# A change to a kernel

A Trainium2 kernel in raw Bass. Each change is traced through the code before it is run; then its result is given, and at the end why.

## The inputs

From the reference program:

~~~python
D_MODEL = 2048
BATCH = 1
SEQ = 256
DEPTH = 2
CHUNK = 64
N_MIXERS = 2
Q_BLOCK = 128
MLA_HEADS = 16
QK_NOPE = 128
QK_ROPE = 64
V_HEAD = 128
Q_LORA = 512
KV_LORA = 512
ROPE_THETA = 10000.0
MLA_QK = QK_NOPE + QK_ROPE
MLA_WIDTH = MLA_HEADS * V_HEAD
MLA_IN = Q_LORA + KV_LORA + QK_ROPE + MLA_WIDTH
ML_HEADS = 8
ML_QK = 128
ML_V = 256
ML_QK_WIDTH = ML_HEADS * ML_QK
ML_WIDTH = ML_HEADS * ML_V
CONV_W = 4
ML_IN = 2 * ML_QK_WIDTH + 2 * ML_WIDTH + 2 * ML_HEADS + ML_WIDTH
ALPHA = (2 * DEPTH) ** 0.25
BETA = (8 * DEPTH) ** -0.25
EPS = 1e-6
N_A_LAYERS = DEPTH // 2
N_B_LAYERS = DEPTH - N_A_LAYERS
HG_KDIM = 128
HG_HEADS = D_MODEL // HG_KDIM
HG_VDIM = D_MODEL // HG_HEADS
HG_FDIM = HG_HEADS * HG_KDIM
HG_BLOCK = CHUNK // 4
FOX_HDIM = 128
FOX_HEADS = D_MODEL // FOX_HDIM
FORGET_BIAS_INIT = 2.0
_drawn_inputs = setup_inputs
def setup_inputs(seed=0):
    out = dict(first_inputs(seed))
    for name, value in second_inputs(seed + 1).items():
        if name != "x":
            out[name + "_2"] = value
    return out
def setup_inputs(seed=0):
    import zlib
    import numpy as np
    out = dict(_drawn_inputs(seed))
    spreads = {}
    factors = {'mla_q_norm': 8.0,
     'mla_kv_norm': 8.0,
     'ml_conv_b': 3.538,
     'ml_head_norm': 8.0,
     'a_out_norm_w_2': 4.509,
     'kv_norm_w_2': 4.888,
     'kv_f_bias_2': 2.694,
     'k_norm_w_2': 8.0,
     'b_norm_w_2': 4.725,
     'b_q_norm_w_2': 8.0,
     'b_out_norm_w_2': 6.076}
    for name, (base, spread) in spreads.items():
        noise = np.random.default_rng([zlib.crc32(name.encode()), seed]).standard_normal(out[name].shape)
        drawn = base * np.exp(spread * noise) if base else spread * noise
        out[name] = __import__('jax').numpy.asarray(drawn.astype(out[name].dtype))
    for name, factor in factors.items():
        out[name] = (out[name] * factor).astype(out[name].dtype)
    return out
~~~

## The kernel

This version passes the check below. Parts that the changes do not touch are left out, as marked.

~~~python
from contextlib import ExitStack
import numpy as np
import concourse.bass as bass
from concourse import mybir
F32 = mybir.dt.float32
F32R = mybir.dt.float32r
I32 = mybir.dt.int32
U8 = mybir.dt.uint8
ALU = mybir.AluOpType
ACT = mybir.ActivationFunctionType
AX = mybir.AxisListType.X
P = 128
# ... lines 13 to 33 left out
class Own:
# ... lines 35 to 37 left out
    def mark(self, ins):
        ins.then_inc(self.sem, 1)
        self.n += 1
    def sync(self):
        self.eng.wait_ge(self.sem, self.n + self.it * self.per)
    def then(self, ins):
        self.mark(ins)
# ... lines 45 to 52 left out
def build(nc, a, out):
    with ExitStack() as ctx:
        sb = lambda name, shape, dt=F32: ctx.enter_context(nc.sbuf_tensor(name, shape, dt))
        sem = lambda name: ctx.enter_context(nc.semaphore(name))
# ... lines 57 to 79 left out
        ps = ctx.enter_context(nc.psum_tensor("ps", [P, 4, COLS], F32))
# ... lines 81 to 104 left out
        pool_own, act_own, dve_own = sem("pool_own"), sem("act_own"), sem("dve_own")
# ... lines 106 to 110 left out
        tr_pe = sem("tr_pe")
        tr_tmp = sem("tr_tmp")
        tr_hi, tr_lo = sem("tr_hi"), sem("tr_lo")
# ... lines 114 to 164 left out
        phase("l0_out", out_tiles("mla_w_out"), 1)
# ... lines 166 to 187 left out
        def query_parts(raw, split):
            r = raw.rearrange("p k (h d) -> p k h d", d=QH)
            s_ = [split[:, :, 0:2 * NOPE], split[:, :, 2 * NOPE:]]
            s_ = [v.rearrange("p k (h d) -> p k h d", h=2) for v in s_]
            return [(r[:, :, :, 0:NOPE], s_[0]), (r[:, :, :, NOPE:], s_[1])]
        def high(act, name, p, it=0):
# ... lines 194 to 199 left out
            if by_features(name, k):
                for raw, split in query_parts(unit_of(wraw, n, RAW, w), unit_of(whi, n, SPLIT, w)):
                    m = nc.scalar.activation(split, raw, ACT.Copy)
# ... lines 203 to 205 left out
        def low(dve, name, p, it=0):
# ... lines 207 to 210 left out
            if by_features(name, k):
                his = query_parts(unit_of(wraw, n, RAW, w), unit_of(whi, n, SPLIT, w))
                los = query_parts(unit_of(wraw, n, RAW, w), unit_of(wlo, n, SPLIT, w))
                for (raw, hi), (_, lo) in zip(his, los):
                    m = nc.vector.tensor_tensor(lo, raw, hi.bitcast(F32), ALU.subtract)
# ... lines 216 to 219 left out
        def products(pe, name, p, src, it=0, blocks=(0, 1), ahead=lambda k: None):
# ... lines 221 to 227 left out
            if w <= NARROW:
                for j in range(KT):
                    ahead(j)
                    o = acc[0:w, tt % 2, 0, 0:T]
                    hi, lo, kk = src(k, j)
# ... lines 233 to 235 left out
                    m = nc.tensor.matmul(o, wh, lo[:, kk, :], start=False, stop=j == kt - 1)
                m.then_inc(w_used, 1)
                return
            if by_features(name, k):
                parts = [(0, q, n), (2, q, n)] + ([(1, 0, n - 1), (1, q, n)] if q else [])
                for i, k0, unit in parts:
                    o = acc[:, tt % 2, i // 2, i % 2 * T:i % 2 * T + T]
                    for j in range(KU):
                        hi, lo, kk = src(k, k0 + j)
# ... lines 245 to 247 left out
                        m = nc.tensor.matmul(o, wh, lo[:, kk, :], start=False, stop=k0 + j == kt - 1)
# ... lines 249 to 251 left out
            if keys_values(name, k):
                for h, k0, unit in [(0, q, n)] + ([(1, 0, n - 1), (1, q, n)] if q else []):
                    o, ov = acc[:, tt % 2, 0, h * T:(h + 1) * T], acc[:, tt % 2, 1, h * T:(h + 1) * T]
                    o3 = ov.rearrange("p (h d) -> p h d", h=2)
                    for j in range(KU):
                        hi, lo, kk = src(k, k0 + j)
# ... lines 258 to 262 left out
                        nc.tensor.matmul(o, wh, lo[:, kk, :], start=False, stop=end)
                        xh, xl = [v[:, kk, h * P:(h + 1) * P] for v in (hi, lo)]
# ... lines 265 to 271 left out
            for j in range(KU):
                for b in blocks:
                    o = acc[:, tt % 2, b, 0:w]
                    hi, lo, kk = src(k, q + j)
                    xh, xl = hi[:, kk, b * P:(b + 1) * P], lo[:, kk, b * P:(b + 1) * P]
# ... lines 277 to 285 left out
        def first_products(pe, name, src, turned):
            for b in range(TB):
                for p in range(SPLIT):
                    if p % 2 == 0:
                        pe.wait_ge(tr_lo, turned - 8 + 4 * b + p // 2 + 1)
# ... lines 291 to 320 left out
        def length(name):
            return units(PHD[name][1])
        def late(name, at):
            return min(at + LAG, length(name) - 1)
        def step(eng, split, evac, name, p, it=0, prev=None):
            split(eng, name, p, it)
# ... lines 327 to 339 left out
        def turn_pe(pe, cnt, srcs, backwards=False):
            c = cnt.n
            if c >= 4:
                pe.wait_ge(tr_lo, c - 3)
            for j, s in enumerate(srcs):
                o = ps[:, c % 4, j * P:(j + 1) * P]
                m = nc.tensor.transpose(reverse(o) if backwards else o, s, ident[:])
            m.then_inc(tr_pe, 1)
            cnt.n += 1
        def turn_act(act, cnt, dst, weighted):
            c = cnt.n
            if weighted:
                act.wait_ge(tr_tmp, cnt.w + 1)
                src = tmpT[:, cnt.w % 2, :].rearrange("p (k t) -> p k t", t=P)
                cnt.w += 1
            else:
                act.wait_ge(tr_pe, c + 1)
                src = ps[:, c % 4, :].rearrange("p (k t) -> p k t", t=P)
            nc.scalar.activation(dst, src, ACT.Copy).then_inc(tr_hi, 1)
            cnt.n += 1
        def turn_dve(dve, cnt, dst_hi, dst_lo, col=None):
            c = cnt.n
            bank = ps[:, c % 4, :].rearrange("p (k t) -> p k t", t=P)
            if col is not None:
                dve.wait_ge(tr_pe, c + 1)
                src = tmpT[:, cnt.w % 2, :].rearrange("p (k t) -> p k t", t=P)
                nc.vector.tensor_tensor(src, bank, col.unsqueeze(2).to_broadcast([P, 4, P]),
                                        ALU.mult).then_inc(tr_tmp, 1)
                cnt.w += 1
            else:
                src = bank
            dve.wait_ge(tr_hi, c + 1)
            nc.vector.tensor_tensor(dst_lo, src, dst_hi.bitcast(F32), ALU.subtract).then_inc(tr_lo, 1)
            cnt.n += 1
        def ln_cols(n, q, j):
            k = 4 * q + j
            return colC[:, 16 * n + k:16 * n + k + 1], colC[:, 32 + 16 * n + k:33 + 16 * n + k]
        def ta_bank(hl, b, q):
            return TA[hl][:, 4 * q:4 * q + 4, b * P:(b + 1) * P]
        def ln_slot(q):
# ... lines 380 to 385 stand in the diff
            t = ln_slot(q)
            for j in range(4):
                w, s = ln_cols(n, q, j)
# ... lines 389 to 398 stand in the diff
        def ln_affine_dve(dve, cnt, n, c, q):
            dve.wait_ge(tr_pe, c + 1)
            dve.wait_ge(tr_lo, c - 1)
            t = ln_slot(q)
            for j in range(4):
                w, s = ln_cols(n, q, j)
                m = nc.vector.tensor_scalar(t[:, j * P:(j + 1) * P], ps[:, c % 4, j * P:(j + 1) * P], w, s,
                                            ALU.mult, ALU.add)
            m.then_inc(tr_tmp, 1)
            cnt.w += 1
        def ln_lo(dve, cnt, b, q):
            dve.wait_ge(tr_hi, cnt.n + 1)
            nc.vector.tensor_tensor(ta_bank(1, b, q), ln_turned(q),
                                    ta_bank(0, b, q).bitcast(F32), ALU.subtract).then_inc(tr_lo, 1)
            cnt.n += 1
        A = Carve()
        lat = A(2 * TB * LORA)
        cq = lat.rearrange("p (b n) -> p b n", b=TB)
        ez, og0 = [v.rearrange("p (b n) -> p b n", b=TB) for v in (lat[:, 0:1024], lat[:, 1024:2048])]
        krT = A(T)
        qw = [A(3 * T), A(3 * T)]
        qT0 = [v[:, 0:2 * T].rearrange("p (h t) -> p h t", t=T) for v in qw]
        qraw = [v[:, 2 * T:] for v in qw]
        krf = qw[1][0:ROPE, 2 * T:]
        kvw = [A(4 * T) for _ in range(2)]
        kT0 = [v[:, 0:2 * T].rearrange("p (h t) -> p h t", t=T) for v in kvw]
        v0 = [v[:, 2 * T:].rearrange("p (b n) -> p b n", b=TB) for v in kvw]
        zw = [A(TB, 512) for _ in range(4)]
        early = Carve()
        early.at = A.at - 2048
        stage_rows, posi, angle, invf = early(3, P), early(T).bitcast(I32), early(4, T), early(32)
        freq, sign = early(2)[:, 0:1], early(2)[:, 0:1]
        cosT, sinT, rt = A(T), A(T), A(2, T)
        qrT0 = A(2, T)
        sS, sPT = A(2, 384), A(2, 384)
        A = Carve()
        A.at = 4 * D
        hn = A(TB, D)
        lnw, lnb = arena[:, 0:D], arena[:, D:2 * D]
        def sems(layer, names):
            return {n: sem(f"l{layer}_{n}") for n in names.split()}
# ... lines 440 to 445 left out
        class Heads:
            def __init__(self, l, scale, mask, qk, v, S, PT):
                self.l, self.scale, self.mask, self.qk, self.v, self.S, self.PT = l, scale, mask, qk, v, S, PT
# ... lines 449 to 458 left out
            def mask_max(self, dve, own, g, hh):
# ... lines 460 to 464 left out
                nc.vector.scalar_tensor_tensor(s, ps[:, w, 0:384], self.scale, self.mask[:], ALU.mult,
                                               ALU.add).then_inc(self.l["msk"], 1)
# ... lines 467 to 470 left out
            def weights(self, act, g, hh):
# ... lines 472 to 476 left out
                for b in range(TB):
                    v = s[:, 0:P] if b == 0 else s[:, P:384]
                    nc.scalar.activation(v, v, ACT.Exp, bias=sm[:, 2 * w + b:2 * w + b + 1],
# ... lines 480 to 529 left out
            s = int(name[3])
            z = Z_FIRST[s + 1] - Z_FIRST[s]
            if k < z:
                return zw[Z_FIRST[s] + k][:, b, :]
            pr = (k - z) // 2
            if (k - z) % 2 == 0:
                return qw[pr][:, 0:2 * T] if b == 0 else qraw[pr]
            return kvw[pr][:, b * 2 * T:(b + 1) * 2 * T]
        RES = {"l0_out": 0, "l1_out": 1, "l2_out": 2, "l3_out": 3}
        def DST(name, k, b, it, eng):
            return [dst_l0, dst_l1, dst_l2, dst_l3][int(name[1])](name, k, b, it)
        def FREE(eng, name, k, it):
            [free_l0, free_l1, free_l2, free_l3][int(name[1])](eng, name, k, it)
        def free_l0(eng, name, k, it):
            if name == "l0_in":
                return
            s = int(name[3])
            z = Z_FIRST[s + 1] - Z_FIRST[s]
            if k < z:
                eng.wait_ge(l0["lat_sq"], 4)
                eng.wait_ge(rope_ok, 2)
                return
            pr = (k - z) // 2
            if (k - z) % 2 == 0:
                eng.wait_ge(l0["kr_T"], 2)
                if s > 0:
                    eng.wait_ge(l0["sc"], 2 * (2 * s + pr) - 2)
                    eng.wait_ge(l0["rope"], 2 * (2 * s + pr) - 2)
            else:
                if 4 * s + 2 * pr - 2 > 0:
                    eng.wait_ge(l0["pv"], 4 * s + 2 * pr - 2)
        def z_landed(eng, s):
            at = max(i for i in range(4) if Z_FIRST[i] <= s < Z_FIRST[i + 1])
            landed(eng, f"l0_{at}", s - Z_FIRST[at])
        def l0_tile(s, pr, kind):
            return Z_FIRST[s + 1] - Z_FIRST[s] + 2 * pr + kind
        def spread(n, nu, first=0):
            return [first + i * (nu - first) // n for i in range(n)]
        L0_STAGES = 11
        L0_PHASES = ["l0_0", "l0_1", "l0_2", "l0_3", "l0_out"]
        def l0_at(name):
            return spread(L0_STAGES, 12 if name == "l0_out" else length(name))
        def l0_late(s):
            return [at + LAG for at in l0_at(L0_PHASES[s + 1])]
        A = Carve()
        ow, zw1 = A(TB, 4 * MV), A(TB, COLS)
        arg = A(2, 384)
        A.at = 2 * D
        qkw1 = A(2 * TB * COLS)
        qkw = [v.rearrange("p (b n) -> p b n", b=TB) for v in (qkw1[:, 0:1024], qkw1[:, 1024:2048])]
        hq = qkw1.rearrange("p (b h n) -> p b h n", b=TB, h=4)
        VW = MV + 2
        vw = A(TB, 4, VW)
        PAD = 4
        cin = A(4, PAD + T)
        qkT = A(8 * T)
        qT1, kT1 = [v.rearrange("p (h t) -> p h t", t=T) for v in (qkT[:, 0:4 * T], qkT[:, 4 * T:])]
        esc = A(4 * T)
        gt = qkT[0:16, 6 * T:7 * T]
        negM = TBf[0][:, KT - 1, :]
        acol, emcol = A(TB, 8), A(TB, 8)
        last = A(6 * T)
        grow = last[0:8, :].rearrange("p (a t) -> p a t", t=T)
        wst = last[:, 0:384]
        def l1_at(s, k):
            return ("l1_1", k) if s else ("l1_0", k - 1) if k else ("l1_g", 0)
        def l1_tile(name, k):
            return (1, k) if name == "l1_1" else (0, k + 1) if name == "l1_0" else (0, 0)
        L1_GATES = ("l1_g", 1)
        l1 = sems(1, "g_in g_pe g_row g_e g_m g_pe2 g_col q_pe q_c y_ok y_e q_r sc arg ex sel st nm "
                     "den h ssq var rs og ge z_ok pads")
        def dst_l1(name, k, b, it):
            if (name, k) == L1_GATES:
                return gt[:, b * P:(b + 1) * P]
            s, k = l1_tile(name, k)
            if k < 2:
                return qkw[k][:, b, :]
            if k < 4:
                return vw[:, b, 2 * (k - 2):2 * (k - 2) + 2, 0:MV]
            if k < 6:
                return ow[:, b, (k - 4) * COLS:(k - 3) * COLS]
            return zw1[:, b, :]
        def free_l1(eng, name, k, it):
# ... lines 613 to 623 left out
            elif k < 6:
                if s > 0:
                    eng.wait_ge(tr_pe, L1_TURNS[s][k - 4])
# ... lines 627 to 658 left out
        l2 = sems(2, "tq tf qT nf lf kx kt ge gs dg at df ee op lv sel pv sq ss v rs on og ogp tmp hi lo back rev masks")
# ... lines 660 to 691 left out
        l3 = sems(3, "r_dg r_row f_row f_e f_ok kss qss oss ksq kv_ krs kn kt kT qsq qv qrs qn qt qT sc msk mx ex pt ptc pv o "
                     "ge gs sq v rs on og ogp tmp hi lo")
# ... lines 694 to 759 left out
        def _(pool):
# ... lines 761 to 764 left out
            own.mark(nc.gpsimd.memset(eps_col, EPS))
            own.mark(nc.gpsimd.memset(ones[:], 1.0))
# ... lines 767 to 769 left out
            for i in range(32):
                f = float(np.float32(THETA) ** (-np.float32(2 * i) / np.float32(ROPE)))
                own.mark(nc.gpsimd.memset(invf[:, i:i + 1], f))
            own.sync()
            for part in (slice(0, P), slice(T, 384)):
                own.mark(nc.gpsimd.memset(mask[0:64, part.start + 64:part.stop], NEG))
# ... lines 776 to 803 left out
            own.mark(nc.gpsimd.memset(cin[:, :, 0:PAD], 0.0))
            own.mark(nc.gpsimd.memset(mask[:], 0.0))
            own.mark(nc.gpsimd.memset(vw[:, :, :, MV:VW], 1.0))
# ... lines 807 to 832 left out
        def _(act):
# ... lines 834 to 843 left out
            def rstd(v, lnv, r):
                own.then(nc.scalar.activation(lnv, v, ACT.Ln))
                return nc.scalar.activation(r, lnv, ACT.Exp, scale=-0.5)
            def evac(name, k, it=0):
# ... lines 848 to 850 left out
                if name in SCALED:
                    tile_done(act, name, k, it)
                    act.wait_ge(nrm_a, SCALED[name])
                    nc.scalar.activation(DST(name, k, 0, it, act), result(name, k, 0, P), ACT.Copy,
                                         scale=nrm[:, 0, 2:3]).then_inc(out_b0, 1)
                    return
                evac_act(act, name, k, DST(name, k, 0, it, act), it)
            def ln_rstd(n, b):
                act.wait_ge(nrm_v, 2 * n + b + 1)
                own.then(nc.scalar.activation(nrm[:, b, 1:2], mv[:, b, 1:2], ACT.Ln, bias=eps_col))
                nc.scalar.activation(nrm[:, b, 2:3], nrm[:, b, 1:2], ACT.Exp, scale=-0.5).then_inc(nrm_a, 1)
# ... lines 862 to 885 left out
            def ln_params(layer):
                act.wait_ge(tr_lo, turn.n)
                act.dma_start(lnw, a["ln_w"][layer:layer + 1, :].to_broadcast([P, D])).then_inc(lnp_in, 16)
                act.dma_start(lnb, a["ln_b"][layer:layer + 1, :].to_broadcast([P, D])).then_inc(lnp_in, 16)
            def l0_side(s, p, at):
                def z_exp():
# ... lines 892 to 894 left out
                    act.wait_ge(tr_pe, turn.n)
                    own.then(nc.scalar.activation(ez, zw[s], ACT.Exp, scale=-1.0))
                    own.then(nc.scalar.activation(ez, ez, ACT.Ln, bias=1.0))
                    nc.scalar.activation(ez, ez, ACT.Exp, scale=-1.0).then_inc(l0["z_e"], 1)
# ... lines 899 to 901 left out
                if p == at[0]:
                    z_exp()
                if p == at[2]:
                    mla.weights(act, s, 0)
                    mla.weights(act, s, 1)
                if p == at[3]:
                    mla.copy(act, s, 0)
                if p == at[4]:
                    mla.copy(act, s, 1)
                if p == at[6]:
                    mla.weights(act, s, 2)
                    mla.weights(act, s, 3)
                if p == at[7]:
                    mla.copy(act, s, 2)
                if p == at[8]:
                    mla.copy(act, s, 3)
                if p == at[10]:
                    back()
            for p in range(length("l0_0")):
                step(act, high, evac, "l0_0", p, 0, ("l0_in", 0))
                if p == 1:
                    latents()
                if p == 2:
                    latents2()
                if 3 <= p < 7:
                    latents3(p - 3)
            for s in range(1, 5):
                name = L0_PHASES[s]
                for p in range(length(name)):
                    step(act, high, evac, name, p, 0, (L0_PHASES[s - 1], 0))
                    if s >= 2:
                        l0_side(s - 2, p + length(L0_PHASES[s - 1]), l0_late(s - 2))
                    l0_side(s - 1, p, l0_late(s - 1))
                    if name == "l0_out" and p == 22:
                        ln_params(0)
            def ln_change(n, name):
                c = turn.n
                affine = lambda b, q: ln_affine_act(act, own, n, c + 4 * b + q, q)
                hi = lambda b, q: ln_hi(act, own, turn, b, q)
                split = lambda p: step(act, high, evac, name, p)
# ... lines 942 to 949 stand in the diff
                hi(0, 2)
                ln_rstd(n, 1)
                affine(0, 3)
                hi(0, 3)
                affine(1, 0)
                hi(1, 0)
                affine(1, 2)
                hi(1, 1)
                split(4)
                hi(1, 2)
                affine(1, 3)
                hi(1, 3)
            ln_change(0, "l1_g")
            for p in range(SPLIT + 1, length("l1_g")):
                step(act, high, evac, "l1_g", p)
            def gates_b():
                act.wait_ge(l1["g_row"], 2)
                own.then(nc.scalar.activation(grow[:, 5, :], grow[:, 5, :], ACT.Exp))
                nc.scalar.activation(grow[:, 5, :], grow[:, 5, :], ACT.Ln, bias=1.0).then_inc(l1["g_e"], 1)
            def gates_c():
                act.wait_ge(l1["g_pe2"], 1)
                act.wait_ge(l1["g_col"], 1)
                nc.scalar.activation(emcol, ps[:, 3, 16:32].rearrange("p (b h) -> p b h", b=TB), ACT.Exp,
                                     scale=-1.0).then_inc(l1["g_col"], 1)
            def window_in(s, j):
                n = 2 * s + j
                act.wait_ge(l1["q_pe"], n + 1)
                if n > 0:
                    act.wait_ge(l1["y_ok"], 4 * n)
                act.wait_ge(l1["pads"], 2)
                nc.scalar.activation(cin[:, :, PAD:], ps2(0).rearrange("p (h t) -> p h t", t=T),
                                     ACT.Copy).then_inc(l1["q_c"], 1)
            def conv_sigmoid(s, j):
                n = 2 * s + j
                act.wait_ge(l1["y_ok"], 4 * n + 4)
                y = (qT1, kT1)[j].rearrange("p h t -> p (h t)")
                if s > 0:
                    act.wait_ge(l1["z_ok"], 4 * s)
                if n > 0:
                    act.wait_ge(l1["q_r"], n)
                own.then(nc.scalar.activation(esc, y, ACT.Exp, scale=-1.0))
                own.then(nc.scalar.activation(esc, esc, ACT.Ln, bias=1.0))
                nc.scalar.activation(esc, esc, ACT.Exp, scale=-1.0).then_inc(l1["y_e"], 1)
# ... lines 993 to 995 left out
            def cell(s, c):
                act.wait_ge(l1["den"], c + 1)
                for b in range(TB):
# ... lines 999 to 1001 left out
                    nc.scalar.activation(hq[:, b, c % 4, :], ps[:, 2 + b, 0:MV], ACT.Copy, scale=r).then_inc(l1["h"], 1)
# ... lines 1003 to 1010 left out
            def gate_exp(s, j, b):
# ... lines 1012 to 1015 left out
                own.mark(nc.scalar.activation(esc[:, 0:COLS], ow[:, b, j * COLS:(j + 1) * COLS], ACT.Exp, scale=-1.0))
                own.then(nc.scalar.activation(esc[:, COLS:], zw1[:, b, :], ACT.Exp, scale=-1.0))
                own.then(nc.scalar.activation(esc, esc, ACT.Ln, bias=1.0))
                nc.scalar.activation(esc, esc, ACT.Exp, scale=-1.0).then_inc(l1["ge"], 1)
# ... lines 1020 to 1062 left out
            def stream_scale(b):
                act.wait_ge(tr_src, 2 + b + 1)
                own.then(nc.scalar.activation(hn[:, b, :], x_res[:, b, :], ACT.Square, accum_out=nrm[:, b, 3:4]))
                own.then(nc.scalar.activation(nrm[:, b, 1:2], nrm[:, b, 3:4], ACT.Ln, scale=1.0 / D, bias=eps_col))
                nc.scalar.activation(nrm[:, b, 2:3], nrm[:, b, 1:2], ACT.Exp, scale=-0.5).then_inc(nrm_a, 1)
            def l2_side(g, u):
# ... lines 1069 to 1071 left out
                def forget():
# ... lines 1073 to 1075 left out
                    nc.scalar.activation(dT[:, 0, :], dT[:, 0, :], ACT.Ln, bias=1.0).then_inc(l2["lf"], 1)
                def gate():
# ... lines 1078 to 1080 left out
                    nc.scalar.activation(e, gw2.rearrange("p b n -> p (b n)"), ACT.Exp, scale=-1.0).then_inc(l2["ge"], 1)
                    act.wait_ge(l2["ge"], 1 + 3 * g)
                    nc.scalar.activation(e, e, ACT.Ln, bias=1.0).then_inc(l2["ge"], 1)
                    act.wait_ge(l2["ge"], 2 + 3 * g)
                    nc.scalar.activation(e, e, ACT.Exp, scale=-1.0).then_inc(l2["ge"], 1)
# ... lines 1086 to 1091 left out
                def decays(j):
# ... lines 1093 to 1097 left out
                    for c in (0, 1):
                        nc.scalar.activation(d[:, :, c, :], d[:, :, c, :], ACT.Exp,
                                             scale=1.0 if c and j else -1.0).then_inc(l2["ee"], 1)
                def norm():
# ... lines 1102 to 1108 left out
                    nc.scalar.activation(sm[:, 48:56], sm[:, 40:48], ACT.Exp, scale=-0.5).then_inc(l2["rs"], 1)
# ... lines 1110 to 1156 left out
            def forget():
# ... lines 1158 to 1160 left out
                nc.scalar.activation(frow[:, 1, :], frow[:, 1, :], ACT.Ln, bias=1.0).then_inc(l3["f_e"], 1)
            def squares(done, src):
                nc.scalar.activation(ps2(2), src.rearrange("p b n -> p (b n)"), ACT.Square).then_inc(done, 1)
            def inverse_root(v, rs, g):
# ... lines 1165 to 1167 left out
                nc.scalar.activation(sm[:, 48:56], sm[:, 40:48], ACT.Exp, scale=-0.5).then_inc(rs, 1)
            def kv_side(g, p):
# ... lines 1170 to 1173 left out
                def keys():
                    act.wait_ge(l3["kt"], g + 1)
                    act.wait_ge(l3["f_ok"], 2)
                    nc.scalar.activation(kT3[:, group(0, g), :].rearrange("p h t -> p (h t)"), ps2(0), ACT.Copy,
                                         scale=colB[:, 80:81]).then_inc(l3["kT"], 1)
# ... lines 1179 to 1196 left out
            def q_side(g, u):
# ... lines 1198 to 1202 left out
                def turned():
                    act.wait_ge(l3["qt"], g + 1)
                    nc.scalar.activation(qT3.rearrange("p h t -> p (h t)"), ps2(0), ACT.Copy,
                                         scale=sm[:, 56:57]).then_inc(l3["qT"], 1)
# ... lines 1207 to 1211 left out
                def gate(b):
# ... lines 1213 to 1217 left out
                    nc.scalar.activation(e, gw3[:, b, :], ACT.Exp, scale=-1.0).then_inc(l3["ge"], 1)
                    act.wait_ge(l3["ge"], 3 * (2 * g + b) + 1)
                    nc.scalar.activation(e, e, ACT.Ln, bias=1.0).then_inc(l3["ge"], 1)
                    act.wait_ge(l3["ge"], 3 * (2 * g + b) + 2)
                    nc.scalar.activation(e, e, ACT.Exp, scale=-1.0).then_inc(l3["ge"], 1)
# ... lines 1223 to 1265 left out
        def _(dve):
            own = Own(dve, dve_own)
            turn = Turn()
            def constants():
# ... lines 1270 to 1276 left out
                for c in (colC[:, 16:32], colC[:, 48:64]):
                    own.mark(nc.vector.tensor_tensor(c, c, colB[:, 0:16], ALU.mult))
                own.mark(nc.vector.tensor_tensor(pick[:], ident[:, 0:16], ident[:, 32:48], ALU.add))
# ... lines 1280 to 1283 left out
            def angles(j):
                arg, k, r = angle[:, 0, :], angle[:, 1, :], angle[:, 2 + j, :]
                if j == 0:
# ... lines 1287 to 1290 left out
                    own.then(nc.vector.tensor_reduce(freq, k[:, 0:P], AX, ALU.add))
                    own.then(nc.vector.tensor_copy(arg, posi))
                    own.then(nc.vector.tensor_scalar(arg, arg, freq, None, ALU.mult))
                own.then(nc.vector.tensor_scalar(k, arg, float(1 / two_pi), 0.25 * j, ALU.mult, ALU.add))
                own.then(nc.vector.tensor_scalar(k, k, magic, None, ALU.add))
                own.then(nc.vector.tensor_scalar(k, k, -magic, None, ALU.add))
                own.then(nc.vector.scalar_tensor_tensor(r, k, -c1, arg, ALU.mult, ALU.add))
                own.then(nc.vector.scalar_tensor_tensor(r, k, -c2, r, ALU.mult, ALU.add))
                own.then(nc.vector.scalar_tensor_tensor(r, k, -c3, r, ALU.mult, ALU.add))
                if j:
                    own.then(nc.vector.tensor_scalar(r, r, float(np.pi / 2), None, ALU.add))
# ... lines 1302 to 1315 left out
            def last_residual(name, b):
# ... lines 1317 to 1321 left out
                nc.vector.scalar_tensor_tensor(x_res[:, b, 3 * COLS:], x_res[:, b, 3 * COLS:],
                                               ALPHA if RES[name] < 2 else 1.0, acc[:, n % 2, b, :],
                                               ALU.mult, ALU.add).then_inc((out_b0, out_b1)[b], 1)
# ... lines 1325 to 1327 left out
            def residual(name, k):
                al = ALPHA if RES[name] < 2 else 1.0
                c = slice(k * COLS, (k + 1) * COLS)
                for b, done in enumerate((out_b0, out_b1)):
# ... lines 1332 to 1335 left out
                    if name == "l3_out" and k == 3 and b == 1:
                        for h in range(2):
                            v = x_res[:, b, k * COLS + h * T:k * COLS + (h + 1) * T]
                            nc.vector.scalar_tensor_tensor(v, v, al, acc[:, (TILE[name] + k) % 2, b, h * T:(h + 1) * T],
                                                           ALU.mult, ALU.add).then_inc(done, 1)
                        continue
                    nc.vector.scalar_tensor_tensor(x_res[:, b, c], x_res[:, b, c], al,
                                                   acc[:, (TILE[name] + k) % 2, b, :],
                                                   ALU.mult, ALU.add).then_inc(done, 1)
# ... lines 1345 to 1371 left out
            def statistics(n):
                dve.wait_ge(x_done, 8 * (n + 1))
                for b in range(TB):
                    own.mark(nc.vector.bn_aggr(mv[:, b, :], bstat[:, b, :, :].rearrange("p k s -> p (k s)")))
# ... lines 1376 to 1386 left out
            def ln_stream(n, i):
# ... lines 1388 to 1393 left out
                if i > 0:
                    own.sync()
                    b, c = piece(i - 1)
                    m = nc.vector.tensor_tensor(x_res[:, b, c], x_res[:, b, c], lnb[:, c], ALU.add)
                    if i % half == 0:
                        m.then_inc(tr_src, 1)
                if i < len(pieces):
                    b, c = piece(i)
                    own.mark(nc.vector.tensor_tensor(x_res[:, b, c], x_res[:, b, c], lnw[:, c], ALU.mult))
# ... lines 1403 to 1410 left out
            def rotate(x, rows):
                own.mark(nc.vector.tensor_tensor(rt[0:rows, 0, :], x, cosT[0:rows, :], ALU.mult))
                for r in range(0, rows, ROPE):
                    u, w = slice(r, r + 32), slice(r + 32, r + 64)
                    own.mark(nc.vector.tensor_tensor(rt[u, 1, :], x[w, :], sinT[w, :], ALU.mult))
                    own.mark(nc.vector.tensor_tensor(rt[w, 1, :], x[u, :], sinT[u, :], ALU.mult))
                own.sync()
            def key_part():
# ... lines 1419 to 1421 left out
                for h in range(2):
                    nc.vector.tensor_tensor(krT[h * ROPE:(h + 1) * ROPE, :], rt[0:ROPE, 0, :], rt[0:ROPE, 1, :],
                                            ALU.add).then_inc(l0["kr_T"], 1)
# ... lines 1425 to 1435 left out
            def l0_side(s, p, at):
                name = f"l0_{s}"
                def rope(pr):
# ... lines 1439 to 1445 left out
                    for h in range(2):
                        o = slice(h * ROPE, (h + 1) * ROPE)
                        nc.vector.tensor_tensor(qrT0[o, h, :], rt[o, 0, :], rt[o, 1, :],
                                                ALU.add).then_inc(l0["rope"], 1)
# ... lines 1450 to 1471 left out
                    out_(0)
                if p == at[5]:
                    out_(1)
                if p == at[6]:
                    mla.mask_max(dve, own, s, 2)
                    mla.mask_max(dve, own, s, 3)
                if p == at[8]:
                    out_(2)
                if p == at[9]:
                    out_(3)
                if p == at[10]:
                    back()
            for p in range(length("l0_0")):
                step(dve, low, evac, "l0_0", p, 0, ("l0_in", 0))
                if p == 1:
                    dve.wait_ge(l0["lat_sq"], 4)
                    nc.vector.tensor_scalar(sm[:, SMALL + 4:SMALL + 8], sm[:, SMALL:SMALL + 4], 1.0 / LORA, EPS,
                                            ALU.mult, ALU.add).then_inc(l0["lat_v"], 1)
                if p == 2:
                    latents2()
                if 3 <= p < 7:
                    latents3(p - 3)
                if p == 7:
                    key_part()
            for s in range(1, 5):
                name = L0_PHASES[s]
                for p in range(length(name)):
                    step(dve, low, evac, name, p, 0, (L0_PHASES[s - 1], 0))
                    if s >= 2:
                        l0_side(s - 2, p + length(L0_PHASES[s - 1]), l0_late(s - 2))
                    l0_side(s - 1, p, l0_late(s - 1))
            def ln_change(n, done, name):
                c = turn.n
                affine = lambda b, q: ln_affine_dve(dve, turn, n, c + 4 * b + q, q)
                lo = lambda b, q: ln_lo(dve, turn, b, q)
                split = lambda p: step(dve, low, evac, name, p)
                last_residual(done, 0)
                ln_stats(n, done, 0)
# ... lines 1510 to 1516 stand in the diff
                ln_stats(n, done, 1)
                lo(0, 1)
                split(2)
                ln_scale(n, 1, 0, 1)
                lo(0, 2)
                split(3)
                ln_scale(n, 1, 1, 4)
                lo(0, 3)
                lo(1, 0)
                affine(1, 1)
                lo(1, 1)
                lo(1, 2)
                split(4)
                lo(1, 3)
            ln_change(0, "l0_out", "l1_g")
            for p in range(SPLIT + 1, length("l1_g")):
                step(dve, low, evac, "l1_g", p)
                for i in {6: (0,), 7: (1,), 8: (2, 3)}.get(p, ()):
                    ln_stream(0, i)
            def gates_a():
                landed(dve, *L1_GATES)
                nc.vector.tensor_scalar(gt, gt, gbias[:, 0:1], None, ALU.add).then_inc(l1["g_in"], 1)
            def gates_b():
                dve.wait_ge(l1["g_pe"], 1)
                f = ps[0:8, 2, T:2 * T]
                own.then(nc.vector.tensor_copy(grow[:, 1, :], f))
                nc.vector.scalar_tensor_tensor(grow[:, 5, :], grow[:, 1, :], -1.0, grow[:, 1, :], ALU.mult,
                                               ALU.min).then_inc(l1["g_row"], 1)
                nc.vector.tensor_copy(grow[:, 0, :], ps[0:8, 2, 0:T]).then_inc(l1["g_row"], 1)
                own.mark(nc.vector.tensor_scalar(grow[:, 1, :], grow[:, 1, :], 0.0, None, ALU.min))
            def gates_b2():
                own.sync()
                dve.wait_ge(l1["g_e"], 1)
                dve.wait_ge(l1["g_row"], 2)
                own.then(nc.vector.tensor_tensor(grow[:, 1, :], grow[:, 1, :], grow[:, 5, :], ALU.subtract))
                own.then(nc.vector.tensor_tensor_scan(grow[:, 2, :], ones[0:8, 0:T], grow[:, 1, :], 0.0, ALU.mult,
                                                      ALU.add))
                own.mark(nc.vector.tensor_tensor(grow[:, 3, :], grow[:, 0, :], grow[:, 2, :], ALU.subtract))
            def gates_b3():
                own.sync()
                own.then(nc.vector.tensor_tensor_scan(grow[:, 4, :], grow[:, 3, :], grow[:, 3, :], 0.0, ALU.max,
                                                      ALU.max))
                nc.vector.tensor_tensor(grow[:, 5, :], grow[:, 2, :], grow[:, 4, :], ALU.add).then_inc(l1["g_m"], 1)
                own.mark(nc.vector.tensor_scalar(grow[:, 4, :], grow[:, 4, :], -1.0, None, ALU.mult))
# ... lines 1561 to 1570 left out
            def conv(s, j, heads):
# ... lines 1572 to 1578 left out
                for h in heads:
                    own.mark(nc.vector.tensor_scalar(y[:, h, :], cin[:, h, PAD - 3:PAD - 3 + T], cw(0, h),
                                                     colA[:, 72 + ch(h):73 + ch(h)], ALU.mult, ALU.add))
                for w in (1, 2):
                    own.sync()
                    for h in heads:
                        own.mark(nc.vector.scalar_tensor_tensor(y[:, h, :], cin[:, h, PAD - 3 + w:PAD - 3 + w + T],
                                                                cw(w, h), y[:, h, :], ALU.mult, ALU.add))
                own.sync()
                for h in heads:
                    nc.vector.scalar_tensor_tensor(y[:, h, :], cin[:, h, PAD:PAD + T], cw(3, h), y[:, h, :],
                                                   ALU.mult, ALU.add).then_inc(l1["y_ok"], 1)
# ... lines 1591 to 1598 left out
            def weigh(s, c):
# ... lines 1600 to 1604 left out
                for b in range(TB):
                    n = slice(0, T) if b == 0 else slice(T, 384)
                    nc.vector.tensor_scalar(g[:, n], ps[:, 0, b * P:T], acol[:, b, c:c + 1], 0.0, ALU.add,
# ... lines 1608 to 1612 left out
            def cell(s, c):
                dve.wait_ge(l1["nm"], c + 1)
                d = sm[:, 16 + 2 * (c % 2):18 + 2 * (c % 2)]
                for b in range(TB):
                    own.mark(nc.vector.tensor_scalar(d[:, b:b + 1], ps[:, 2 + b, MV:MV + 1], -1.0, emcol[:, b, c:c + 1],
# ... lines 1618 to 1624 left out
                nc.vector.tensor_scalar(sm[:, 24:26], sm[:, 20:22], 1.0 / MV, EPS, ALU.mult,
                                        ALU.add).then_inc(l1["var"], 1)
# ... lines 1627 to 1693 left out
            def l2_side(g, u):
# ... lines 1695 to 1699 left out
                def decay():
# ... lines 1701 to 1703 left out
                    own.mark(nc.vector.tensor_tensor(dT[:, 0, :], flat(kT2), f, ALU.subtract))
                def sums():
                    own.sync()
                    nc.vector.memset(bT2[:, 4:8, 0:1], 0.0).then_inc(l2["kx"], 1)
                    for n in range(8):
                        nc.vector.tensor_tensor_scan(bT2[:, n, n // 4:n // 4 + P], ones[:, 0:P], kT2[:, n, :], 0.0,
                                                     ALU.mult, ALU.add).then_inc(l2["kx"], 1)
# ... lines 1711 to 1735 left out
                def scale(j):
# ... lines 1737 to 1751 left out
                def diag():
# ... lines 1753 to 1758 left out
                    scale(0)
                    distance(2)
                def level(j):
                    h = P >> j
                    scale(j + 1)
# ... lines 1764 to 1774 left out
                def norm():
                    dve.wait_ge(l2["sq"], 2 + 2 * g)
                    nc.vector.tensor_reduce(sm[:, 32:40], dT[:, 0, :].rearrange("p (n d) -> p n d", d=HD), AX,
                                            ALU.add).then_inc(l2["ss"], 1)
                    dve.wait_ge(l2["ss"], 1 + g)
                    nc.vector.tensor_scalar(sm[:, 32:40], sm[:, 32:40], 1.0 / HD, EPS, ALU.mult,
                                            ALU.add).then_inc(l2["v"], 1)
# ... lines 1782 to 1791 left out
                def back():
# ... lines 1793 to 1800 left out
                    for b in range(TB):
                        t = tmpT[:, b, :].rearrange("p (k t) -> p k t", t=P)
                        dve.wait_ge(l2["hi"], b + 1 + TB * g)
                        nc.vector.tensor_tensor(heads_of(TBf[1], g, b), t, heads_of(TBf[0], g, b).bitcast(F32),
                                                ALU.subtract).then_inc(l2["lo"], 1)
# ... lines 1806 to 1853 left out
            def stream_scale():
# ... lines 1855 to 1857 left out
                nc.vector.scalar_tensor_tensor(nrm[:, :, 0], mv[:, :, 1], EPS, nrm[:, :, 3], ALU.add,
                                               ALU.add).then_inc(nrm_v, 1)
# ... lines 1860 to 1864 left out
            own.mark(nc.vector.tensor_scalar(sm[:, 56:57], colB[:, 81:82], HD ** -0.5, None, ALU.mult))
            dve.wait_ge(l1["pads"], 2)
            def forget():
# ... lines 1868 to 1870 left out
                own.then(nc.vector.tensor_scalar(frow[:, 0, :], frow[:, 0, :], gbias[:, 1:2], None, ALU.add))
# ... lines 1872 to 1878 left out
                own.then(nc.vector.tensor_tensor_scan(frow[:, 3, :], ones[0:16, 0:T], frow[:, 1, :], 0.0, ALU.mult,
                                                      ALU.add))
                nc.vector.tensor_copy(negF, frow[:, 3, :]).then_inc(l3["f_ok"], 1)
            def head_norm(dst, src, sq, ss, vs, rs, on, g):
                dve.wait_ge(sq, g + 1)
                nc.vector.tensor_reduce(sm[:, 32:40], ps2(2).rearrange("p (n d) -> p n d", d=HD), AX,
                                        ALU.add).then_inc(ss, 1)
                dve.wait_ge(ss, g + 1)
                nc.vector.tensor_scalar(sm[:, 32:40], sm[:, 32:40], 1.0 / HD, EPS, ALU.mult, ALU.add).then_inc(vs, 1)
# ... lines 1888 to 1916 left out
            def q_side(g, u):
# ... lines 1918 to 1934 left out
                def back():
# ... lines 1936 to 1943 left out
                    for b in range(TB):
                        t = tmpT[:, b, :].rearrange("p (k t) -> p k t", t=P)
                        dve.wait_ge(l3["hi"], 2 * g + b + 1)
                        nc.vector.tensor_tensor(heads_of(TA[1], g, b), t, heads_of(TA[0], g, b).bitcast(F32),
                                                ALU.subtract).then_inc(l3["lo"], 1)
# ... lines 1949 to 1988 left out
        def _(pe):
# ... lines 1990 to 2000 left out
            pe.wait_ge(tr_lo, turn.n)
# ... lines 2002 to 2015 left out
            def l0_side(s, p, at):
                name = f"l0_{s}"
                def scores(pr):
# ... lines 2019 to 2022 left out
                    pe.wait_ge(l0["rope"], 2 * c2 + 2)
                    if c2 > 0:
                        pe.wait_ge(l0["msk"], 2 * c2)
                    pe.wait_ge(tr_lo, turn.n)
                    mla.scores(pe, s, 2 * pr)
                    mla.scores(pe, s, 2 * pr + 1)
                def back():
                    pe.wait_ge(l0["o"], 2 * (4 * s + 4))
                    for b in range(TB):
                        turn_pe(pe, turn, [og0[:, b, i * P:(i + 1) * P] for i in range(4)])
                if p == at[2]:
                    scores(0)
                if p == at[3]:
                    mla.turn(pe, s, 0)
                if p == at[4]:
                    mla.values(pe, s, 0)
                    mla.turn(pe, s, 1)
                if p == at[5]:
                    mla.values(pe, s, 1)
                if p == at[6]:
                    scores(1)
                if p == at[7]:
                    mla.turn(pe, s, 2)
                if p == at[8]:
                    mla.values(pe, s, 2)
                    mla.turn(pe, s, 3)
                if p == at[9]:
                    mla.values(pe, s, 3)
                if p == at[10]:
                    back()
            for p in range(length("l0_0")):
                if p == 8:
                    pe.wait_ge(tr_lo, 12)
                products(pe, "l0_0", p, lambda k, q: latent_src(k, q, 0))
                if p == 1:
                    latents2()
            for s in range(1, 4):
                for p in range(length(f"l0_{s}")):
                    products(pe, f"l0_{s}", p, lambda k, q: latent_src(k, q, s))
                    l0_side(s - 1, p, l0_at(f"l0_{s}"))
            for p in range(length("l0_out") - SPLIT):
                if p == 0:
                    pe.wait_ge(tr_lo, 18)
                if p == 12:
                    pe.wait_ge(tr_lo, 20)
                products(pe, "l0_out", p, out0_src)
                l0_side(3, p, l0_at("l0_out"))
            def ln_turn(n, b, q):
                pe.wait_ge(xn_ok, 4 * n + 2 * b + (1 if q == 0 else 2))
                turn_block(x_res, b, q, n == 1 and b == 1)
            def ln_change(n, done, src, name):
                at = turn.n
                last = lambda b, i: products(pe, done, length(done) - SPLIT + i, src, 0, (b,))
                new = lambda b, p: products(pe, name, p, in_src, 0, (b,))
                for i in range(SPLIT):
                    last(0, i)
                for i in range(3):
                    last(1, i)
                ln_turn(n, 0, 0)
                ln_turn(n, 0, 1)
                last(1, 3)
                ln_turn(n, 0, 2)
                ln_turn(n, 0, 3)
                pe.wait_ge(tr_lo, at + 1)
                new(0, 0)
                new(0, 1)
                pe.wait_ge(tr_lo, at + 2)
                new(0, 2)
                ln_turn(n, 1, 0)
                new(0, 3)
                for q in range(1, 4):
                    ln_turn(n, 1, q)
                pe.wait_ge(tr_lo, at + 5)
                new(1, 0)
                new(1, 1)
                pe.wait_ge(tr_lo, at + 6)
                new(1, 2)
                new(1, 3)
                return at
            at = ln_change(0, "l0_out", out0_src, "l1_g")
            for p in range(SPLIT, length("l1_g")):
                if p in (4, 6):
                    pe.wait_ge(tr_lo, at + 7 + (p - 4) // 2)
                products(pe, "l1_g", p, in_src)
            def gates_a():
                pe.wait_ge(l1["g_in"], 1)
                pe.wait_ge(tr_lo, turn.n)
# ... lines 2110 to 2119 left out
            def window(s, j):
                landed(pe, *l1_at(s, j))
                pe.wait_ge(tr_lo, turn.n)
# ... lines 2123 to 2184 left out
            for p in range(length("l1_out") - SPLIT):
                if p == 0:
                    pe.wait_ge(tr_lo, L1_BASE + 6)
                if p == 12:
                    pe.wait_ge(tr_lo, L1_BASE + 8)
# ... lines 2190 to 2246 left out
            for p in range(SPLIT, length("l2")):
                if p in (4, 6):
                    pe.wait_ge(tr_lo, at + 7 + (p - 4) // 2)
# ... lines 2250 to 2261 left out
            for p in range(length("l2_out") - SPLIT):
                if p == 0:
                    pe.wait_ge(l2["lo"], 6)
                if p == 12:
                    pe.wait_ge(l2["lo"], 8)
# ... lines 2267 to 2282 left out
            def last_turn(k):
# ... lines 2284 to 2286 left out
                if k % 4 == 0:
                    pe.wait_ge(tr_lo, at + k // 2 + 2)
# ... lines 2289 to 2295 left out
            def kv_side(g, p):
                if p == 5:
                    pe.wait_ge(l3["kn"], 2 * g + 2)
                    pe.wait_ge(tr_lo, turn.n)
                    turn_window(l3["kt"])
            for p in range(length("l3_kv")):
# ... lines 2302 to 2304 left out
                if p == 9:
                    pe.wait_ge(tr_lo, turn.n)
# ... lines 2307 to 2315 left out
            def q_side(g, u):
                def queries():
                    pe.wait_ge(l3["qn"], 2 * g + 2)
                    pe.wait_ge(l3["kT"], 4)
                    if g > 0:
                        pe.wait_ge(l3["lo"], 2 * g)
# ... lines 2322 to 2355 left out
            pe.wait_ge(tr_lo, turn.n)
# ... lines 2357 to 2365 left out
            for p in range(length("l3_out") - SPLIT):
                if p == 0:
                    pe.wait_ge(l3["lo"], 6)
                if p == 12:
                    pe.wait_ge(l3["lo"], 8)
# ... lines 2371 to 2391 left out
~~~

## The check

Each version is built for the chip and then run in the instruction-level simulator with its race detector on. The run must end, and the outputs must be finite and agree with the reference within bounds. A version can fail by a data race, a semaphore race, a deadlock, NaN or inf, wrong values, a read of memory that it has not written, or a refusal by the build. The simulator fills memory that was never written with NaN and refuses most reads of bytes that still belong to an earlier tile. The race detector takes semaphore waits and drains, with what follows from them, as order. Queue order serves between TensorE's matmuls and transposes, except in the row-tile case below; on another engine it does not order a compute instruction's write after an earlier compute instruction's read, whatever the distance. It also counts as data races, when nothing orders them, two engines on one PSUM bank and 32-partition quadrant, reads included; two matmuls from different row tiles of one tiling mode into one bank and quadrant; and two Pool instructions in which different Q7 cores both read or both write the same 16 partitions, the cores being counted from each operand's start partition. A wait on an engine's compute instruction covers its earlier compute instructions. Most reads of SBUF or PSUM bytes last written under another tensor's name are refused, padding included.

## Change 1, to the kernel above

~~~diff
--- before.py
+++ after.py
@@ -380,6 +380,24 @@
             return tmpT[:, q % 2, :]
         def ln_turned(q):
             return ln_slot(q).rearrange("p (k t) -> p k t", t=P)
+        def ln_half_act(act, own, n, c, q):
+            act.wait_ge(tr_pe, c + 1)
+            act.wait_ge(tr_lo, c - 1)
+            t = ln_slot(q)
+            for j in range(2):
+                w, s = ln_cols(n, q, j)
+                own.mark(nc.scalar.activation(t[:, j * P:(j + 1) * P], ps[:, c % 4, j * P:(j + 1) * P],
+                                              ACT.Identity, bias=s, scale=w))
+        def ln_half_dve(dve, cnt, n, c, q):
+            dve.wait_ge(tr_pe, c + 1)
+            dve.wait_ge(tr_lo, c - 1)
+            t = ln_slot(q)
+            for j in range(2, 4):
+                w, s = ln_cols(n, q, j)
+                m = nc.vector.tensor_scalar(t[:, j * P:(j + 1) * P], ps[:, c % 4, j * P:(j + 1) * P], w, s,
+                                            ALU.mult, ALU.add)
+            m.then_inc(tr_tmp, 1)
+            cnt.w += 1
         def ln_affine_act(act, own, n, c, q):
             act.wait_ge(tr_pe, c + 1)
             act.wait_ge(tr_lo, c - 1)
@@ -389,10 +407,10 @@
                 own.mark(nc.scalar.activation(t[:, j * P:(j + 1) * P], ps[:, c % 4, j * P:(j + 1) * P],
                                               ACT.Identity, bias=s, scale=w))
         def ln_hi(act, own, cnt, b, q):
-            if q == 1:
+            if q == 1 or b == 0 and q == 0:
                 act.wait_ge(tr_tmp, cnt.w + 1)
                 cnt.w += 1
-            else:
+            if q != 1 or b == 0:
                 own.sync()
             nc.scalar.activation(ta_bank(0, b, q), ln_turned(q), ACT.Copy).then_inc(tr_hi, 1)
             cnt.n += 1
@@ -942,8 +960,9 @@
                 ln_rstd(n, 0)
                 for p in range(3):
                     split(p)
-                affine(0, 0)
+                ln_half_act(act, own, n, c, 0)
                 hi(0, 0)
+                ln_half_act(act, own, n, c + 1, 1)
                 hi(0, 1)
                 affine(0, 2)
                 split(3)
@@ -1510,7 +1529,8 @@
                 ln_scale(n, 0, 0, 1)
                 ln_scale(n, 0, 1, 4)
                 split(0)
-                affine(0, 1)
+                ln_half_dve(dve, turn, n, c, 0)
+                ln_half_dve(dve, turn, n, c + 1, 1)
                 last_residual(done, 1)
                 lo(0, 0)
                 split(1)
~~~

### Trace

**Step 1. The hunks.**
- Hunk 1 adds `ln_half_act` (ACT, j = 0, 1) and `ln_half_dve` (DVE, j = 2, 3). Both read `ps[:, c % 4, ...]` and the `colC` columns, write `tmpT[:, q % 2, :]`, and wait on `tr_pe` and `tr_lo`. ACT marks `act_own`; DVE increments `tr_tmp` once and advances `cnt.w`.
- Hunk 2 alters the conditions in `ln_hi`: the `tr_tmp` wait and `own.sync()` now both apply to (b, q) = (0, 0) and (0, 1).
- Hunk 3 (ACT `ln_change`) replaces `affine(0, 0)` by a half on turn c, and puts a half on turn c + 1 between `hi(0, 0)` and `hi(0, 1)`.
- Hunk 4 (DVE `ln_change`) replaces `affine(0, 1)` by halves on turns c and c + 1.

**Step 2. Operands and shapes.** `ps` is `[P, 4, COLS]` in F32. The turn code places four blocks of P = 128 columns in `ps[:, c % 4, :]`, and `rearrange("p (k t) -> p k t", t=P)` with k = 4 makes COLS 512. One index of the second dimension is therefore 512 × 4 = 2048 bytes, exactly one PSUM bank per partition. ACT takes columns 0:256 and DVE takes 256:512 of that bank, over all 128 partitions. In `tmpT` the same split gives disjoint columns of one slot. The DVE instruction has one PSUM tensor input and two `[P, 1]` scalars, the same form as in `ln_affine_dve`, and writes fp32 to SBUF. These operands are legal.

**Step 3. The `tr_tmp` count.** Do the waits still match the increments? Let W be `cnt.w` on both engines at entry. Before the change, DVE raised it for (0,1) and (1,1), two in all, and ACT waited W+1 and W+2. Now DVE raises W+1 in half(c, 0), W+2 in half(c+1, 1), and W+3 in `affine(1, 1)`. ACT waits W+1 in `hi(0,0)`, W+2 in `hi(0,1)`, and W+3 in `hi(1,1)`. For (1,0), (0,2), (0,3), (1,2) and (1,3), only `own.sync()` runs. All increments come from DVE in its order, so counts and Python counters agree at exit.

**Step 4. Does each `hi` cover both halves?** `hi(0,0)` reads all 512 columns of slot 0. Columns 256:512 are covered by `act.wait_ge(tr_tmp, cnt.w + 1)`, since the increment is on j = 3 and a wait on an engine's compute instruction covers its earlier compute instructions. Columns 0:256 are covered by `own.sync()`, because `if q != 1 or b == 0` is true. For `hi(0,1)`, q is 1 but b is 0, so both waits run again. The `lo` instructions on DVE wait for `tr_hi`, which follows these reads, so they inherit both halves.

**Step 5. Reuse of the `tmpT` slots.** Half(c, 0) writes slot 0 after `tr_lo >= c - 1`. An earlier ACT read of `tmpT` belongs to a turn whose `tr_lo` instruction on DVE waited for its `tr_hi`, so the new DVE writes come after those ACT reads. Slot 1 is first filled by half(c+1, 1), with wait `tr_lo >= c`. `affine(0, 2)` on ACT rewrites slot 0 after `tr_lo >= c + 1`, which `lo(0, 0)` raises. That reader and, through `tr_hi`, `hi(0,0)` are then done. The slots hold.

**Step 6. Can the engines block each other?** PE issues `ln_turn(n, 0, 0)` and `ln_turn(n, 0, 1)` after `last(1, 2)`. These need `xn_ok`, 4n+1 and 4n+2, from lines before the DVE halves (`ln_scale(n, 0, 0, 1)` and `ln_scale(n, 0, 1, 4)`, whose bodies are left out). DVE then passes `tr_pe >= c + 1` and `c + 2` and reaches `last_residual(done, 1)`. PE's `last(1, 3)` does not wait for ACT's new `tr_tmp` waits in any printed line. ACT's `hi(0,0)` waits for DVE's first half, which waits only for PE and for old `tr_lo` values. No cycle appears.

**Step 7. Who reads bank c % 4, and when?** For turn c, ACT runs:

`act.wait_ge(tr_pe, c + 1)`, `act.wait_ge(tr_lo, c - 1)`, then two activations from `ps[:, c % 4, 0:128]` and `[128:256]`.

DVE runs:

`dve.wait_ge(tr_pe, c + 1)`, `dve.wait_ge(tr_lo, c - 1)`, then two `tensor_scalar` from `ps[:, c % 4, 256:384]` and `[384:512]`.

Both are released by the same transpose increment. Is there any path between the two pairs? From ACT to DVE: DVE's previous work is `split(0)`, whose ACT counterpart `high` comes three splits before the ACT half. It says nothing of the ACT activations. From DVE to ACT: the first printed wait of ACT on the DVE half is `tr_tmp` in `hi(0, 0)`, after the ACT reads. ACT's `ln_rstd(n, 0)` waits on `nrm_v`, from DVE statistics before the half. The left-out body of `step` cannot be read, but on ACT it comes before the half and on DVE `split(1)` comes after it. An order through it from DVE to ACT would need ACT's early splits to wait on DVE's later half, whose completion is signalled only on `tr_tmp`, or on DVE instructions after it.

The Trainium skill's PSUM page says that two different engines on the same bank and 32-partition quadrant at once collide, reads against reads and disjoint columns included. All four quadrants are shared here. So this pair is a bank conflict with no ordering edge.

**Step 8. Turn c + 1.** ACT's second half starts after `hi(0, 0)` has passed `tr_tmp >= W + 1`, so it is ordered after DVE's first half only. DVE's second half follows its first directly, under `tr_pe >= c + 2`. With bank (c + 1) % 4, ACT reads 0:256 and DVE reads 256:512, again without an edge between them. ACT waits for W + 2 only later, in `hi(0, 1)`. The same conflict arises a second time.

**Step 9. The contrast with whole-bank code.** In the old form each bank of a turn had one affine reader: ACT for (0,0), DVE for (0,1). The following `hi` and `lo` read `tmpT` in SBUF, where there is no bank rule. Halving the bank by columns is what makes the two engines meet; halving by columns in SBUF stays harmless.

**Step 10. Weighing.** Counts, slots, operands and progress all close, and the values computed would be those of the original formula. What remains is the pair of ACT and DVE PSUM reads in one bank and all quadrants, first for turn c and then for turn c + 1. No wait separates them on any schedule, and both start from one semaphore value. The forecast is a data race reported as a PSUM bank conflict at the first `ln_change(0, ...)`.

Verdict before the run: it fails with a data race (chance of passing: 3 in 100).

### Result

The version failed with a data race.

~~~text
PsumBankConflict: PSUM bank conflict (core 0): DVE READ(ps) and the earlier Activation READ(ps) both use PSUM bank 4, partitions 0-31, and nothing orders them: the earlier instruction is Activation instruction #248 and engine DVE is only synchronized with Activation instructions through #245.
Prior Instruction I-2089 : ACT Activation wait:S[tr_lo]>=19 out=[dt.float32@tmpT_set:[[1024, 128], [1, 128]]] in=[dt.float32@ps_set:[[2048, 128], [1, 128]], dt.float32@colC_set+32:[[64, 128], [1, 1]], dt.float32@colC_set:[[64, 128], [1, 1]], 0] func=ActivationFunctionType.Identity  update:S[act_own]++1
Current Instruction I-5042 : DVE TensorScalarPtr wait:S[tr_lo]>=19 out=[dt.float32@tmpT_set+256:[[1024, 128], [1, 128]]] in=[dt.float32@ps_set+256:[[2048, 128], [1, 128]], dt.float32@colC_set+2:[[64, 128], [1, 1]], dt.float32@colC_set+34:[[64, 128], [1, 1]]] op0=AluOpType.mult reverse0=False op1=AluOpType.add reverse1=False apply_transpose=False is_tensor_scalar_addr=False is_scalar_tensor_tensor=False is_tensor_tensor_scan=False negate_second_output=False 
~~~

## Trying a fix

Step 7 found this: Activation I-2089, Activation instruction #248, and DVE I-5042 read bank 4 in `ps`, both under `tr_lo` >= 19, while DVE is synchronized only through #245. Step 8's pair needs the same cure: each ACT half must follow DVE's `tr_tmp` increment.

~~~diff
--- before.py
+++ after.py
@@ -961,6 +961,8 @@
                 for p in range(3):
                     split(p)
+                act.wait_ge(tr_tmp, turn.w + 1)
                 ln_half_act(act, own, n, c, 0)
                 hi(0, 0)
+                act.wait_ge(tr_tmp, turn.w + 1)
                 ln_half_act(act, own, n, c + 1, 1)
                 hi(0, 1)
~~~

The waits ask for W+1, then W+2, because `hi(0, 0)` advances `turn.w` between them; each covers both DVE reads of that bank. Neither DVE half waits for ACT's halves, so no cycle shows. The remaining risk is three increments instead of two per change: later weighted turns swap `tmpT` slots. The printed PE waits on `tr_lo` likely order that reuse, though left-out lines decide it, so passing is likely. Chance of passing: 87 in 100.

The patched version passed the check.

The run confirms that the two `tr_tmp` waits close both conflicts; the patched version was not run on a chip. The patch cures the fault and keeps the column split. It gives up the overlap of the two halves of one bank. "each ACT half must follow DVE's `tr_tmp` increment" is too strong: DVE halves waiting for ACT's reads would order the bank too. The slot remark partly rests on left-out lines.

## Why change 1 failed

The rule comes from the check and from the Trainium skill's PSUM page: two engines on one bank and 32-partition quadrant need an order, even for two reads of disjoint columns. Before the change, each turn's bank had one affine reader.

The conflict is not only a rule of the simulator. The skill page reports `PSUM_COLLISION` and wrong data for ScalarE and VectorE reads that overlap in time. Whether these short reads would overlap on a chip was not run.

The trace in hindsight. The forecast was right, and steps 7 and 8 decided it.

The message settles step 7's doubt about the left-out body of `step`: no order through it reaches ACT's half-read. Step 6 rested on the left-out `ln_scale` bodies for `xn_ok`; the patched version ran to the end with both halves kept, so no deadlock came from there.

The second conflict, in step 8 for turn c + 1 (21, bank index 1), was not reached by the message. The patched version orders that pair by its own wait, which no run tested alone.

To carry over. When work on PSUM is split between two engines, by columns or otherwise, check whether both parts, reads included, touch one 2 KiB bank and 32-partition quadrant. If they do, one part must be ordered after the other, in either direction. A shared starting wait gives them no order, and a wait for the other part's result that stands after an engine's own access comes too late to order that access.
